# A change to a kernel

A Trainium2 kernel in Tile. Each change is traced through the code before it is run; then its result is given, and at the end why.

## The inputs

From the reference program:

~~~python
D_MODEL = 1024
BATCH = 1
SEQ = 256
DEPTH = 1
GRID_W = 64
CTX_LEN = 256
ATTN_WIDTH = 512
N_HEADS = 8
N_KV_HEADS = 2
HEAD_DIM = ATTN_WIDTH // N_HEADS
KV_REP = N_HEADS // N_KV_HEADS
KV_WIDTH = N_KV_HEADS * HEAD_DIM
CONV_WIDTH = D_MODEL - ATTN_WIDTH
CONV_HEADS = 8
CONV_K = 3
MIX_WIDTH = ATTN_WIDTH + CONV_WIDTH
IN_COLS = ATTN_WIDTH + 2 * KV_WIDTH + 3 * CONV_WIDTH
ROPE_THETA = 10000.0
ROPE_AXIS_DIM = HEAD_DIM // 2
ROPE_FREQS = ROPE_AXIS_DIM // 2
Q_BLOCK = 128
N_GROUPS = 4
EXPERTS_PER_GROUP = 8
N_EXPERTS = N_GROUPS * EXPERTS_PER_GROUP
TOP_K = 2
D_EXPERT = 768
MOE_BLOCK = 128
N_MOD = 6
EPS = 1e-6
N_META = 16
CHUNK = 128
PAD = CHUNK - N_META
RET_HEADS = 4
RET_DK = D_MODEL // RET_HEADS
RET_DV = 2 * RET_DK
SB_HEADS = D_MODEL // 64
SB_DH = 64
D_FF = -(-8 * D_MODEL // (3 * 256)) * 256
ROPE_BASE = 10000.0
NORM_EPS = 1e-6
GN_EPS = 1e-5
PROJ_WIDTH = sum(PROJ_SPLIT)
_drawn_inputs = setup_inputs
def setup_inputs(seed=0):
    out = dict(first_inputs(seed))
    for name, value in second_inputs(seed + 1).items():
        if name != "x":
            out[name + "_2"] = value
    return out
def setup_inputs(seed=0):
    import zlib
    import numpy as np
    out = dict(_drawn_inputs(seed))
    spreads = {}
    factors = {'norm1_g': 3.33,
     'q_norm_g': 8.0,
     'k_norm_g': 6.264,
     'attn_out_g': 4.248,
     'conv_out_g': 7.474,
     'norm2_g': 3.214,
     'norm_mix_post_2': 3.342,
     'norm_ffn_pre_2': 3.456,
     'norm_ffn_post_2': 4.617}
    for name, (base, spread) in spreads.items():
        noise = np.random.default_rng([zlib.crc32(name.encode()), seed]).standard_normal(out[name].shape)
        drawn = base * np.exp(spread * noise) if base else spread * noise
        out[name] = __import__('jax').numpy.asarray(drawn.astype(out[name].dtype))
    for name, factor in factors.items():
        out[name] = (out[name] * factor).astype(out[name].dtype)
    return out
~~~

## The kernel

This version passes the check below. Parts that the changes do not touch are left out, as marked.

~~~python
import math
from contextlib import ExitStack
import numpy as np
import concourse.bass as bass
import concourse.tile as tile
from concourse import mybir
from concourse._compat import with_exitstack
F32 = mybir.dt.float32
F32R = mybir.dt.float32r
BF = mybir.dt.bfloat16
AF = mybir.ActivationFunctionType
ALU = mybir.AluOpType
AX = mybir.AxisListType
PSUM = bass.MemoryType.PSUM
D = 1024
NE = 32
DE = 768
CAP = 32
EPS = 1e-6
GN_EPS = 1e-5
# ... lines 21 to 27 stand in the diff
    if at is None:
        sd, ss = sum(map(cost, dense)), sum(map(cost, steps))
        at, i, cd, cs = [], 0, cost(dense[0]), 0.0
        for st in steps:
            while i < len(dense) - 1 and cd / sd <= cs / ss:
                i += 1
                cd += cost(dense[i])
            at.append(i)
            cs += cost(st)
    j = 0
    while j < len(steps) and at[j] < 0:
        steps[j]()
        j += 1
    for i, d in enumerate(dense):
        d()
        while j < len(steps) and at[j] <= i:
            steps[j]()
            j += 1
    for st in steps[j:]:
        st()
def costs(c, f):
    f.cost = c
    return f
PK = {
# ... lines 52 to 58 stand in the diff
@with_exitstack
def block_pair_kernel(ctx: ExitStack, tc: tile.TileContext, A, out, dbg=None, stop=None):
    nc = tc.nc
    V, S, T, SP = nc.vector, nc.scalar, nc.tensor, nc.sync
# ... lines 63 to 66 left out
    const = ctx.enter_context(tc.tile_pool(name="const", bufs=1))
    mid_stack = ctx.enter_context(ExitStack())
    raw = ctx.enter_context(tc.tile_pool(name="raw", bufs=RB))
    hlp = [None, PIECE]
    PO = nc.gpsimd
    cnt = [0]
    def nm(s):
# ... lines 74 to 85 stand in the diff
        return ap.rearrange("p (k n) -> p k n", k=k)
    def split_w(ap, shape):
        n = int(np.prod(shape))
        h = hlp[0].tile([128, hlp[1]], F32R, tag="wh", name=nm("wh"))
        l = hlp[0].tile([128, hlp[1]], F32R, tag="wl", name=nm("wl"))
        hv, lv = h[:, :n], l[:, :n]
        if len(shape) == 2:
            hv, lv = kview(hv, shape[0]), kview(lv, shape[0])
        S.activation(hv, ap, AF.Copy)
        V.tensor_sub(lv, ap, hv)
        return hv, lv
# ... lines 97 to 101 left out
        for p, sh in PK[name]:
# ... lines 103 to 108 left out
    def rms_scale(pool, ss, m, n, P=128, eps=EPS):
# ... lines 110 to 112 left out
        t = pool.tile([P, m], F32, tag=f"rms_t{m}", name=nm("rt"), bufs=bf)
        V.tensor_scalar(v, ss, 1.0 / n, eps, op0=ALU.mult, op1=ALU.add)
        S.activation(t, v, AF.Ln)
        S.activation(r, t, AF.Exp, scale=-0.5)
        V.tensor_mul(t, r, r)
        V.tensor_mul(t, t, v)
        V.tensor_scalar(t, t, -0.5, 1.5, op0=ALU.mult, op1=ALU.add)
        V.tensor_mul(r, r, t)
        return r
# ... lines 122 to 129 stand in the diff
    gt2b = mid.tile([128, D], F32, tag="gt2b", name="gt2b")
    pkc = pk_load("pk_c", mid, PO)
    ss2 = mid.tile([128, 2], F32, tag="ss2", name="ss2")
    def t8(name):
        return mid.tile([128, 8, 256], F32, tag="T8", name=name, bufs=2)
    with ExitStack() as p1:
        big = p1.enter_context(tc.tile_pool(name="big", bufs=1, side="right"))
        sm = p1.enter_context(tc.tile_pool(name="sm", bufs=2, side="right"))
        hlp[:] = [p1.enter_context(tc.tile_pool(name="hl1", bufs=2, side="right")), PIECE]
        pq = p1.enter_context(tc.tile_pool(name="pq", bufs=8, space=PSUM))
        def bank(shape):
            t = pq.tile([128, 512], F32, tag="pq", name=nm("pq"))
            v = t[:shape[0], :int(np.prod(shape[1:]))]
            return kview(v, shape[1]) if len(shape) == 3 else v
        sc = sm.tile([128, 8, 2], F32, tag="sc", name="sc")
        S.activation(sc, cc, AF.Exp, scale=-1.0)
        V.tensor_scalar(sc, sc, 1.0, None, op0=ALU.add)
        V.reciprocal(sc, sc)
        cst = sm.tile([128, 8, 32], F32, tag="cst", name="cst", bufs=1)
        V.memset(cst, 0.0)
        V.tensor_mul(cst[:, :, 0:2], sc, cc)
        x_raw = {}
        def load_tok(src, name, keep):
            for t in range(2):
                xt = keep[:, t, :]
# ... lines 155 to 194 stand in the diff
                xnT[name] = t8("T" + name)
            dst, xt = xnT[name], x_raw[name, t]
            xn = sm.tile([128, D], F32, tag="xn", name=nm("xn"), bufs=1)
            ss = sm.tile([128, 1], F32, tag="ss", name=nm("ss"))
            S.activation(xn, xt, AF.Square, accum_out=ss)
            r = rms_scale(sm, ss, 1, D)
            V.tensor_scalar(xn, xt, r, None, op0=ALU.mult)
            xv = xn.rearrange("p (q j) -> p j q", j=8)
            for g in range(2):
                pt = bank([128, 4, 128])
                for j in range(4):
                    T.transpose(pt[:, j], xv[:, 4 * g + j], ident)
# ... lines 207 to 261 stand in the diff
                                         (hL["x"], wh, False, kk == 7)):
                        T.matmul(qk_ps[t], a[:, kk, tk], w[:, 0:512], start=st, stop=sp)
                        T.matmul(kv_ps[t], a[:, kk, tk], w[:, 512:768], start=st, stop=sp)
                    for a, w, st, sp in ((hH["c"], wh, kk == 0, False), (hH["c"], wl, False, False),
                                         (hL["c"], wh, False, kk == 7)):
                        T.matmul(kvc_ps[t], a[:, kk, tk], w[:, 512:768], start=st, stop=sp)
# ... lines 268 to 272 left out
        ssq = sm.tile([128, 24], F32, tag="ssq", name="ssq")
# ... lines 274 to 311 left out
        def k_T():
            pt = bank([128, 4, 128])
# ... lines 314 to 318 left out
        def q_T(t):
            def f():
                pt = bank([128, 4, 128])
                for b in range(4):
                    T.transpose(pt[:, b], qs[:, t, b * 128:(b + 1) * 128], ident)
                S.activation(qT[:, :, t * 128:(t + 1) * 128], pt, AF.Copy)
            return f
        cw, cog, aog, selh, selhT = (pkb[n] for n in ("conv_w", "conv_out_g", "attn_out_g", "selh", "selhT"))
        cv = big.tile([128, 4, 256], F32, tag="cv", name="cv")
# ... lines 328 to 331 left out
        def conv_unit(ch, w3):
            def f():
# ... lines 334 to 336 left out
                wh, wl = split_w(cvt["rv"][:, :, w3 * 128:(w3 + 1) * 128], (8, 128))
# ... lines 338 to 355 left out
        mHL = {}
        def head_sq(src, name):
            prs[name] = bank([8, 256])
            for b in range(4):
                sq = sm.tile([128, 256], F32, tag="cvq", name=nm("cvq"), bufs=1)
                S.activation(sq, src[:, b], AF.Square)
                T.matmul(prs[name], selh[:, b], sq, start=(b == 0), stop=(b == 3))
        def head_r(name):
            prs[name] = rms_scale(sm, prs[name], 256, 1, P=8)
        def head_norm(src, name, g, b0, b):
            if not mHL:
                mHL["H"] = big.tile([128, 8, 256], F32R, tag="Hc", name="mH")
                mHL["L"] = big.tile([128, 8, 256], F32R, tag="Lc", name="mL")
            mH, mL = mHL["H"], mHL["L"]
            pb = bank([128, 256])
            T.matmul(pb, selhT[:8, b], prs[name], start=True, stop=True)
            V.scalar_tensor_tensor(src[:, b], src[:, b], g[:, b:b + 1], pb, op0=ALU.mult, op1=ALU.mult)
            S.activation(mH[:, b0 + b], src[:, b], AF.Copy)
            V.tensor_sub(mL[:, b0 + b], src[:, b], mH[:, b0 + b])
        at = {}
        def sm_S(g, t, i):
            def f():
# ... lines 378 to 380 left out
                mx = sm.tile([128, 1], F32, tag="mx", name=nm("mx"), bufs=3)
# ... lines 382 to 391 left out
        def sm_T(g, t, i):
            def f():
                if i == 0:
                    at[g, t] = t8(nm("PT")).rearrange("p a n -> p (a n)").rearrange("p (b i q) -> p b i q", b=4, i=4)
                Pt = at[g, t, i]
                pt = bank([128, 4, 128])
                for b in range(4):
                    T.transpose(pt[:, b], Pt[:, b * 128:(b + 1) * 128], ident)
                if i % 2:
                    S.activation(at[g, t][:, :, i], pt, AF.Copy)
                else:
                    V.tensor_copy(at[g, t][:, :, i], pt)
            return f
        def sm_V(t):
            def f():
                if "aT" not in at:
                    at["aT"] = big.tile([128, 4, 256], F32, tag="qs", name="aT")
                po = bank([128, 4, 128])
                for b in range(4):
                    for g in range(2):
                        gp = slice(g * 64, (g + 1) * 64)
                        T.matmul(po[gp], vs[:, b, gp], at[g, t][:, b], start=(b == 0), stop=(b == 3),
                                 tile_position=(0, 64 * g))
                S.activation(at["aT"][:, :, t * 128:(t + 1) * 128], po, AF.Copy)
# ... lines 416 to 431 stand in the diff
        for n, hd in enumerate(heads + [None, None]):
            if hd:
                steps.append(sm_S(*hd))
            if n >= 2:
                hp = heads[n - 2]
                steps.append(sm_T(*hp))
                if hp[0] == 1 and hp[2] == 3:
# ... lines 439 to 471 stand in the diff
                V.tensor_mul(tm, pss[2 * t + n], gt1b[:, cs])
# ... lines 473 to 478 stand in the diff
    ps = moe_stack.enter_context(tc.tile_pool(name="ps", bufs=1, space=PSUM))
    def ps_(shape, n, bufs):
        t = ps.tile([128, n], F32, tag=f"ps{n}", name=nm("ps"), bufs=bufs)
        v = t[:shape[0], :int(np.prod(shape[1:]))]
        return kview(v, shape[1]) if len(shape) == 3 else v
    def ps1(shape):
        return ps_(shape, 512, 4)
    def ps2(shape):
        return ps_(shape, 1024, 2)
    W = mo.tile([128, 2, NE], F32, tag="W", name="W")
    W_over = mo.tile([128, 2, NE], F32, tag="W_over", name="W_over")
    cmax = mo.tile([128, 1], mybir.dt.int32, tag="cmax", name="cmax")
    rk2 = mo.tile([128, 2, NE], F32, tag="rk2", name="rk2")
    iom = pkc["iota_m"]
# ... lines 493 to 521 stand in the diff
            return ap[:, :, None].to_broadcast([128, 2, n])
# ... lines 523 to 530 stand in the diff
            V.tensor_tensor(oh, eq, bc(m2, n), op=ALU.is_equal)
            return oh
        gl = lg[:, :, 0:4]
        gm = small([2], "gm")
        ohg = first_max(gl, 4, "g", gm)
        ge = small([2, 4], "ge")
        V.tensor_sub(ge, gl, bc(gm, 4))
        S.activation(ge, ge, AF.Exp)
        gw = small([2], "gw")
        V.tensor_reduce(gw, ge, axis=AX.X, op=ALU.add)
# ... lines 541 to 555 left out
        V.tensor_scalar(w1, p2, 1.0, None, op0=ALU.add)
# ... lines 557 to 570 left out
        rp = ps1([128, 3, NE])
        T.matmul(rp[:, 0], tri, SELb[:, 0], start=True, stop=True)
        T.matmul(rp[:, 1], oneb, SELb[:, 0], start=True, stop=False)
        T.matmul(rp[:, 1], tri, SELb[:, 1], start=False, stop=True)
        T.matmul(rp[:, 2], oneb, SELb[:, 0], start=True, stop=False)
        T.matmul(rp[:, 2], oneb, SELb[:, 1], start=False, stop=True)
        rank = small([2, NE], "rank")
        V.tensor_copy(rank, rp[:, 0:2])
        cm = small([1], "cm")
        V.tensor_reduce(cm, rp[:, 2], axis=AX.X, op=ALU.max)
        V.tensor_copy(cmax, cm)
        V.scalar_tensor_tensor(W_over, rank, float(CAP), W, op0=ALU.is_ge, op1=ALU.mult)
        V.scalar_tensor_tensor(rk2, SEL, -4096.0, rank, op0=ALU.mult, op1=ALU.add)
    dump("W", W)
# ... lines 585 to 590 stand in the diff
        qs_ = slice(4 * q, 4 * q + 4)
        for t in range(2):
            V.tensor_tensor(P[:, t], iom[:, None, :].to_broadcast([128, 4, CAP]),
                            rk2[:, t, qs_, None].to_broadcast([128, 4, CAP]), op=ALU.is_equal)
            V.tensor_tensor(PW[:, t], P[:, t], W[:, t, qs_, None].to_broadcast([128, 4, CAP]), op=ALU.mult)
        px = ps2([128, 8, 128])
        for j in range(8):
# ... lines 598 to 604 stand in the diff
        for t in range(2):
            T.transpose(pw[:, t], PW[:, t].rearrange("p e s -> p (e s)"), ident)
        PWT = mw.tile([128, 2, 128], F32, tag="PWT", name=nm("PWT"), bufs=2)
        S.activation(PWT, pw, AF.Copy)
        return X, PWT
    last_silu = [None]
    def expert_in(X, el, sg, h):
        po = ps1([128, 384])
        for hf in range(2):
            gu = [kview(next_load(), 4) for _ in range(2)]
            for k in range(4):
                kk = 4 * hf + k
                for c in range(4):
                    T.matmul(po[32 * c:32 * c + 32], X[:, kk, el * 32:el * 32 + 32],
                             gu[c // 2][:, k, (c % 2) * 384:(c % 2) * 384 + 384], start=(kk == 0), stop=(kk == 7),
                             tile_position=(0, 32 * c))
# ... lines 621 to 623 left out
    def turn(h):
        hv = h.rearrange("p (q b) -> p b q", b=3)
        pt = ps1([128, 3, 128])
# ... lines 627 to 631 left out
    def expert_out(hT, e, Y):
        po = ps1([128, 256])
        for n in range(2):
            rv = kview(next_load(), 3)
            for b in range(3):
                for c in range(4):
                    T.matmul(po[32 * c:32 * c + 32], hT[:, b, (e % 2) * 64 + n * 32:(e % 2) * 64 + n * 32 + 32],
                             rv[:, b, c * 256:(c + 1) * 256], start=(n == 0 and b == 0), stop=(n == 1 and b == 2),
                             tile_position=(0, 32 * c))
        r0 = (e % 4) * 32
        for c in range(4):
            cs, p = slice(c * 256, (c + 1) * 256), slice(32 * c, 32 * c + 32)
            V.tensor_mul(Y[r0:r0 + 32, cs], po[p], gt2b[p, cs])
    def scatter(PWT, Y):
        for t in range(2):
# ... lines 647 to 649 left out
            V.tensor_add(x_sb[:, t], x_sb[:, t], po.rearrange("p n f -> p (n f)"))
    wg = A["w_gate"].rearrange("e (p j) f -> e p (j f)", j=8)
    wu = A["w_up"].rearrange("e (p j) f -> e p (j f)", j=8)
    wd = A["w_down"].rearrange("e (n p b) f -> e n p (b f)", n=2, b=3)
    chunks = []
    for e in range(NE):
        for hf in range(2):
            chunks += [w[e][:, hf * RN:(hf + 1) * RN] for w in (wg, wu)]
        if e >= 2:
            chunks += [wd[e - 2, n] for n in range(2)]
    chunks += [wd[e, n] for e in (NE - 2, NE - 1) for n in range(2)]
    ahead = []
# ... lines 662 to 675 stand in the diff
        with tc.For_i(0, NE, 1) as e:
            V.tensor_copy(wc[:, :, None], W_over[:, :, bass.ds(e, 1)])
            py = [ps2([128, 2, 512]) for _ in range(2)]
            for b in range(6):
                pg = []
                for w, wt in (("w_gate", wts[0]), ("w_up", wts[1])):
                    wv = kview(wt, 8)
                    SP.dma_start(wv, A[w][bass.ds(e, 1), :, b * 128:(b + 1) * 128]
                                 .rearrange("o (p j) f -> p (o j) f", j=8))
                    po = ps1([128, 256])
                    for k in range(8):
                        T.matmul(po, wv[:, k], xT[:, k], start=(k == 0), stop=(k == 7))
# ... lines 688 to 691 left out
                for t in range(2):
                    for n in range(2):
                        T.matmul(py[t][:, n], hb[:, t * 128:(t + 1) * 128], wts[0][:, n * 512:(n + 1) * 512],
                                 start=(b == 0), stop=(b == 5))
            for t in range(2):
                V.scalar_tensor_tensor(tm, py[t].rearrange("p n f -> p (n f)"), wc[:, t:t + 1], gt2b,
                                       op0=ALU.mult, op1=ALU.mult)
                V.tensor_add(x_sb[:, t], x_sb[:, t], tm)
# ... lines 700 to 702 left out
    def out_unit(e):
        q = e // 4
        expert_out(hTs[e // 2], e, Ys[:, q % 2])
# ... lines 706 to 712 stand in the diff
                    over_capacity()
    for e in range(NE):
        if e % 2 == 0:
            sg = mw.tile([128, 384], F32, tag="sg", name=nm("sg"), bufs=2)
            h = mw.tile([128, 384], F32, tag="h", name=nm("h"), bufs=2)
# ... lines 718 to 732 left out
    s2 = ctx.enter_context(tc.tile_pool(name="s2", bufs=1, reuse_waits="tile"))
    hlp[:] = [ctx.enter_context(tc.tile_pool(name="hl3", bufs=3, reuse_waits="tile")), PIECE]
    pp_pool = ctx.enter_context(tc.tile_pool(name="pp", bufs=8, space=PSUM, reuse_waits="tile"))
# ... lines 736 to 745 left out
    hT = s2.tile([128, 8, 272], F32R, tag="hH", name="h2H")
    hTl = s2.tile([128, 8, 272], F32R, tag="hL", name="h2L")
# ... lines 748 to 752 left out
    def s2_small(m, P=128):
        return s2.tile([128, m], F32, tag=f"s{m}", name=nm("s"), bufs=4)[:P]
    def to_T(xn, P, c0):
        for g in range(2):
            pt = pp([128, 4, P])
            for j in range(4):
                jj = 4 * g + j
# ... lines 760 to 773 left out
    for t in range(2):
# ... lines 775 to 782 left out
        r2 = rms_scale(s2, sa, 1, D)
        V.tensor_mul(r2, r2, r1)
        xn = s2.tile([128, D], F32, tag="junk", name=nm("xn"), bufs=2)
        V.scalar_tensor_tensor(xn, xt, r2, row_b, op0=ALU.mult, op1=ALU.mult)
        to_T(xn, 128, 16 + 128 * t)
        V.tensor_scalar(xt, xt, r1, None, op0=ALU.mult)
    dump("fb", x_sb)
    def proj_T(blk, x0, n, K=8, act=None, po=None):
        aH, aL = act if act else (hT, hTl)
        wh, wl = split_w(blk, (K, 128))
        po = pp([128, n]) if po is None else po
# ... lines 794 to 798 left out
    def proj_tok(blk, n, with_meta):
        po = [pp([128, n]) for _ in range(2)]
        pm = pp([64, n]) if with_meta else None
        def half(hf):
            for q in range(2):
                k0 = 4 * hf + 2 * q
                wh, wl = split_w(blk[:, k0:k0 + 2], (2, n))
                for k in range(2):
                    kk = k0 + k
                    f, l = kk == 0, kk == 7
                    for t in range(2):
                        tk = slice(16 + t * 128, 144 + t * 128)
# ... lines 811 to 813 left out
                    if with_meta:
                        ml = mst[:, kk].rearrange("p a b -> p (a b)")
                        T.matmul(pm, ml, wh[:, k], start=f, stop=False)
                        T.matmul(pm, ml, wl[:, k], start=False, stop=l)
        return po, pm, half
    def sigmoid(dst, src):
        S.activation(dst, src, AF.Exp, scale=-1.0)
        S.activation(dst, dst, AF.Ln, bias=1.0)
        S.activation(dst, dst, AF.Exp, scale=-1.0)
    yret = s2.tile([128, 8, 256], F32, tag="rows", name="yret")
    ysb = s2.tile([128, 8, 256], F32, tag="ysb", name="ysb")
    with ExitStack() as rs:
# ... lines 826 to 831 stand in the diff
            for i, (f0, f1, op) in enumerate(((c, s_, ALU.subtract), (s_, c, ALU.add))):
                t1 = rp.tile([128, 272], F32, tag="rt1", name=nm("rt1"))
                t2 = rp.tile([128, 272], F32, tag="rt2", name=nm("rt2"))
                V.tensor_mul(t1[:, :n], pa, f0)
                V.tensor_mul(t2[:, :n], pb, f1)
                V.tensor_tensor(o[:, i, :n], t1[:, :n], t2[:, :n], op=op)
        def ret_units(h):
            R = {}
            W = A["w_ret"][h]
# ... lines 841 to 863 left out
            def v(i, part):
                def f():
                    if part == 0:
                        R["v"] = proj_tok(tile_(1)[:, :, 128:384] if i == 0 else tile_(2), 256, True)
                    po, pm, half = R["v"]
                    half(part)
                    if part:
                        cs = slice(i * 256, (i + 1) * 256)
                        for t in range(2):
                            S.activation(R["vt"][:, t, cs], po[t], AF.Copy)
                        V.tensor_copy(R["vm"][:, cs], pm[32:64])
                        V.tensor_add(R["vm"][:, cs], R["vm"][:, cs], pm[0:32])
                return f
            def g(i, part):
                def f():
                    if part == 0:
                        R["g"] = proj_tok(tile_(3 + i), 256, False)
                    po, _, half = R["g"]
                    half(part)
                    if part:
                        for t in range(2):
                            d = R["sg"][:, t, i * 256:(i + 1) * 256]
                            sigmoid(d, po[t])
                            V.tensor_mul(d, d, po[t])
# ... lines 888 to 919 left out
                def f():
                    if t == 0:
                        R["yH"] = rp.tile([128, 4, 256], F32R, tag="yrH", name=nm("yrH"))
                        R["yL"] = rp.tile([128, 4, 256], F32R, tag="yrL", name=nm("yrL"))
                    pt = pp([128, 4, 128])
                    for b in range(4):
                        T.transpose(pt[:, b], R["y", t][:, b * 128:(b + 1) * 128], ident)
                    ts_ = slice(t * 128, (t + 1) * 128)
                    S.activation(R["yH"][:, :, ts_], pt, AF.Copy)
                    V.tensor_sub(R["yL"][:, :, ts_], pt, R["yH"][:, :, ts_])
                return f
            def ro(cb):
                def f():
                    if cb % 4 == 0:
                        R["ro"] = kview(load_raw(A["w_ret_out_2"][h, cb // 4], 2048), 4)
                    c0 = (cb % 4) * 128
                    po = proj_T(R["ro"][:, :, c0:c0 + 128], 0, 256, K=4, act=(R["yH"], R["yL"]))
                    if h == 0:
                        S.activation(yret[:, cb], po, AF.Copy)
                    else:
                        V.tensor_add(yret[:, cb], yret[:, cb], po)
# ... lines 941 to 960 left out
                def f():
                    if b == 0:
                        R["q"] = rp.tile([128, 2, 272], F32, tag="q", name=nm("sq"), bufs=2)
                    S.activation(R["q"][:, b, 0:256], proj_T(tile_(0)[:, :, b * 128:b * 128 + 128], 16, 256),
                                 AF.Copy, scale=0.125)
                return f
            def k(b):
                def f():
                    if b == 0:
                        R["k"] = rp.tile([128, 2, 272], F32, tag="k", name=nm("sk"), bufs=2)
                    blk = tile_(1)[:, :, 0:128] if b else tile_(0)[:, :, 256:384]
                    S.activation(R["k"][:, b], proj_T(blk, 0, 272), AF.Copy)
# ... lines 973 to 1031 left out
                def f():
                    if i == 0:
                        R["y"] = [pp([128, 256]) for _ in range(2)]
                    yp, e = R["y"][i // 2][hs(i)], R["e", i]
                    vc = slice(64 * i, 64 * i + 64)
                    T.matmul(yp, R["vt"][:, 0, vc], e[:, 0:256], start=True, stop=False)
                    T.matmul(yp[:, 128:256], R["vt"][:, 1, vc], e[:, 256:384], start=False, stop=False)
# ... lines 1039 to 1053 left out
                def f():
                    if cb == 0:
                        R["ro"] = kview(load_raw(A["w_sb_out_2"][g], 2048), 2)
                    po = proj_T(R["ro"][:, :, cb * 128:(cb + 1) * 128], 0, 256, K=2, act=(R["yH"], R["yL"]))
                    if g == 0:
                        S.activation(ysb[:, cb], po, AF.Copy)
                    else:
                        V.tensor_add(ysb[:, cb], ysb[:, cb], po)
# ... lines 1062 to 1067 left out
            def f():
                if i % 3 == 0:
                    n = min(3, 16 - i)
                    gt["t"] = kview(load_raw(A["w_gates"][:, i * 1024:(i + n) * 1024], n * 1024), 8)
                c0 = (i % 3) * 128
                po = proj_T(gt["t"][:, :, c0:c0 + 128], 16, 256)
                sg = s2.tile([128, D], F32, tag="junk", name=nm("gsg"), bufs=2)[:, 0:256]
                sigmoid(sg, po)
                y = (yret if i < 8 else ysb)[:, i % 8]
                V.tensor_mul(y, y, sg)
# ... lines 1078 to 1094 left out
    def tok_out(loads, K, aH, aL, x0):
        po = [[pp([128, 512]) for _ in range(2)] for _ in range(2)]
        kk = 0
        for src, kn in loads:
            rv = kview(load_raw(src, kn * 1024), kn)
            for k in range(kn):
                wh, wl = split_w(rv[:, k], (1024,))
                f, l = kk == 0, kk == K - 1
                for t in range(2):
                    tk = slice(x0 + t * 128, x0 + t * 128 + 128)
# ... lines 1105 to 1109 left out
    def add_normed(po, rg, t):
# ... lines 1111 to 1117 left out
        for n in range(2):
            cs = slice(n * 512, (n + 1) * 512)
# ... lines 1120 to 1131 left out
        po = tok_out([(A["w_out_2"][:, 0:3072], 3), (A["w_out_2"][:, 3072:6144], 3), (A["w_out_2"][:, 6144:8192], 2)],
                     8, mH, mL, 0)
# ... lines 1134 to 1142 left out
    with ExitStack() as rs:
# ... lines 1144 to 1163 left out
        po = tok_out(loads, NF, fH, fL, 0)
        for t in range(2):
            add_normed(po[t], row_a, t)
            for n in range(2):
                cs = slice(n * 512, (n + 1) * 512)
                SP.dma_start(out[t * 128:(t + 1) * 128, cs], x_sb[:, t, cs])
def pack(inputs):
    g = {k: np.asarray(v) for k, v in inputs.items()}
    f = np.float32
    P = {}
    P["x"] = g["x"].reshape(256, D)
    P["ctx"] = g["ctx"].reshape(256, D)
    P["cc"] = np.stack([g["c"].reshape(128, 8), g["c_ctx"].reshape(128, 8)], -1)
    wm = g["w_mod"].reshape(128, 8, 6, D)
    bm = g["b_mod"].reshape(6, D)
# ... lines 1179 to 1186 stand in the diff
    wq = wi[:, :, :512].reshape(128, 8, 8, 64)[:, :, hp].reshape(128, 8, 512)
    c0 = np.concatenate([wq, wi[:, :, 512:768]], 2)
    cvw = wi[:, :, 768:].reshape(128, 8, 3, 4, 128).transpose(3, 0, 1, 2, 4).reshape(4, 128, RN)
# ... lines 1190 to 1193 left out
    P["qkg"] = np.tile(np.stack([qg, qg[sw], kg, kg[sw]]), (128, 1, 1))
    P["conv_w"] = g["conv_w"].reshape(3, 4, 128).transpose(2, 1, 0)
    P["conv_out_g"] = g["conv_out_g"].reshape(4, 128).T
    P["attn_out_g"] = g["attn_out_g"].reshape(2, 4, 64).transpose(0, 2, 1).reshape(128, 4)
    wo = g["w_out"].reshape(2, 2, 4, 64, D)
# ... lines 1199 to 1205 stand in the diff
    for n in ("final_g", "norm_mix_post_2", "norm_ffn_post_2", "norm_mix_pre_2", "norm_ffn_pre_2"):
        P[n] = g[n].reshape(D)
    P["meta_tokens_2"] = g["meta_tokens_2"].reshape(16, D)
    def blocks(w):
        K, n = w.shape[1], w.shape[2] // 128
        return np.concatenate([w[:, :, i * 128:min(i + 3, n) * 128].reshape(128, -1) for i in range(0, n, 3)], 1)
    w2 = g["w_in_2"].reshape(8, 128, 11264).transpose(1, 0, 2)
    rq, rk, rv, rg, sq, sk, sv, ga, gb = np.split(w2, np.cumsum([1024, 1024, 2048, 2048, 1024, 1024, 1024, 1024]), axis=2)
    wr = []
# ... lines 1215 to 1239 left out
    lg = np.log1p(-(2.0 ** (-5.0 - np.arange(4, dtype=np.float64))))
# ... lines 1241 to 1255 left out
    P["rev8"] = np.tile(np.arange(8, 0, -1, dtype=f), (128, 1))
    P["iota_m"] = np.tile(np.arange(CAP, dtype=f) - f(4096), (128, 1))
# ... lines 1258 to 1272 left out
    sh = np.zeros((128, 4, 8), f)
# ... lines 1274 to 1278 left out
    for name, parts in PK.items():
        cols = []
        for p, sh in parts:
# ... lines 1282 to 1284 left out
        P[name] = np.concatenate(cols, 1)
# ... lines 1286 to 1302 left out
~~~

## The check

Each version is built for the chip and then run in the instruction-level simulator with its race detector on. The run must end, and the outputs must be finite and agree with the reference within bounds. A version can fail by a data race, a semaphore race, a deadlock, NaN or inf, wrong values, a read of memory that it has not written, or a refusal by the build. The simulator fills memory that was never written with NaN and refuses most reads of bytes that still belong to an earlier tile. Tile gives a tile its slot at its first write; tiles of one tag take their slots in the order in which the code first writes them, while other ready work may be reordered; a deadlock over slots is found when the kernel is built.

## Change 1, to the kernel above

~~~diff
--- before.py
+++ after.py
@@ -21,7 +21,7 @@
 PIECE = 1024
 RN = 3072
 RB = 6
-RB2 = 5
+RB2 = 6
 def weave(dense, steps, at=None):
     def cost(f):
         return getattr(f, "cost", 1.0)
@@ -52,7 +52,7 @@
     "pk_a": (("ident", (128,)), ("cc", (8, 2)), ("norm1_g", (8,)), ("bsel", (4, 32))),
     "pk_b": (("conv_w", (4, 3)), ("conv_out_g", (4,)), ("attn_out_g", (4,)), ("selh", (4, 8)), ("selhT", (4, 128)),
              ("cosF", (2, 64)), ("sinS", (2, 64)), ("qkg", (4, 64))),
-    "pk_c": (("w_rt", (8, 36)), ("rev8", (8,)), ("iota_m", (CAP,)), ("tri_lt", (128,))),
+    "pk_c": (("w_rt", (8, 64)), ("rev8", (8,)), ("iota_m", (CAP,)), ("tri_lt", (128,))),
     "pk_d": (("cosr", (272,)), ("sinr", (272,)), ("low_tri", (128,)), ("tri_lt", (128,)), ("low_tri_m", (128,)),
              ("ones_h", (4, 128))),
 }
@@ -74,12 +74,14 @@
         cnt[0] += 1
         return f"{s}_{cnt[0]}"
     extra = {"pool": None, "n": 0}
-    def load_raw(src, n=RN):
+    def raw_tile():
         pool = raw
         if extra["pool"]:
             pool = extra["pool"] if extra["n"] % (RB + RB2) >= RB else raw
             extra["n"] += 1
-        t = pool.tile([128, RN], F32, tag="raw", name=nm("raw"))
+        return pool.tile([128, RN], F32, tag="raw", name=nm("raw"))
+    def load_raw(src, n=RN):
+        t = raw_tile()
         SP.dma_start(t[:, :n], src)
         return t[:, :n]
     def kview(ap, k):
@@ -122,8 +124,6 @@
     S.preload_act_table_set("natural_log_exp_and_others")
     pk = pk_load("pk_a", const, SP)
     ident, cc, n1g, bsel = pk["ident"], pk["cc"], pk["norm1_g"], pk["bsel"][:4]
-    one = const.tile([128, 128], F32, tag="one", name="one")
-    V.memset(one, 1.0)
     x_sb = const.tile([128, 2, D], F32, tag="x_sb", name="x_sb")
     mid = mid_stack.enter_context(tc.tile_pool(name="mid", bufs=1, side="right"))
     c_raw = mid.tile([128, 2, D], F32, tag="AS", name="c_raw")
@@ -155,40 +155,45 @@
                 SP.dma_start(xt, src[t * 128:(t + 1) * 128, :])
                 x_raw[name, t] = xt
         modp, bm = {}, {}
+        hcs = [slice(0, 512), slice(512, 1024)]
         def bias_load(G, eng):
-            bm[G] = sm.tile([4, 512], F32, tag="bmod", name=nm("bmod"), bufs=1)
+            bm[G] = sm.tile([4, 256], F32, tag="bmod", name=nm("bmod"))
             eng.dma_start(bm[G], A["b_mod"][:, G])
         bias_load(0, SP)
         load_tok(A["x"], "x", x_sb)
         pkb = pk_load("pk_b", sm, PO)
-        def mod_unit(G, k):
+        def mod_unit(G, u):
             def f():
-                if k == 0:
-                    modp[G] = bank([128, 512])
+                if u == 0:
+                    modp[G] = bank([128, 256])
                     if G:
                         bias_load(G, PO)
                 po = modp[G]
-                rt = load_raw(A["w_mod"][G, k], 2048)
-                for c in range(4):
-                    pc, tp = po[32 * c:32 * c + 32], (0, 32 * c)
-                    if k == 0:
-                        T.matmul(pc, bsel[:, c], bm[G], start=True, stop=False, tile_position=tp)
-                for c in range(4):
-                    pc, tp = po[32 * c:32 * c + 32], (0, 32 * c)
-                    T.matmul(pc, cst[:, k], rt[:, c * 512:(c + 1) * 512], start=False, stop=(k == 7),
-                             tile_position=tp)
-                if k == 7:
-                    mr = sm.tile([128, 512], F32, tag="mrow", name=nm("mrow"), bufs=1)
+                kn = min(3, 8 - 3 * u)
+                rt = kview(load_raw(A["w_mod"][G][:, u * RN:u * RN + kn * 1024], kn * 1024), 4 * kn)
+                if u == 0:
+                    for c in range(4):
+                        T.matmul(po[32 * c:32 * c + 32], bsel[:, c], bm[G], start=True, stop=False,
+                                 tile_position=(0, 32 * c))
+                for k in range(kn):
+                    for c in range(4):
+                        T.matmul(po[32 * c:32 * c + 32], cst[:, 3 * u + k], rt[:, 4 * k + c], start=False,
+                                 stop=(3 * u + k == 7), tile_position=(0, 32 * c))
+                if u == 2:
+                    mr = sm.tile([128, 256], F32, tag="mrow", name=nm("mrow"))
                     V.tensor_copy(mr, po)
                     modp[G] = mr
-            return costs(0.9, f)
-        def mod_row(G, c, use):
+            return costs(1.5, f)
+        def mod_row(G, use):
             def f():
-                pb = bank([128, 512])
-                p = 32 * c
-                T.matmul(pb, one[p:p + 1], modp[G][p:p + 1], start=True, stop=True, tile_position=(p, 0))
-                use(pb)
-            return costs(0.9, f)
+                for hf in range(2):
+                    pb = bank([128, 512])
+                    for c in range(2):
+                        p = 32 * (2 * hf + c)
+                        T.matmul(pb[:, c * 256:(c + 1) * 256], ident[:, p:p + 1].to_broadcast([128, 128]), modp[G],
+                                 start=True, stop=True)
+                    use(pb, hcs[hf])
+            return costs(1.8, f)
         xnT = {}
         def norm_T(name, t):
             if t == 0:
@@ -207,55 +212,63 @@
                 S.activation(dst[:, 4 * g:4 * g + 4, t * 128:(t + 1) * 128], pt, AF.Copy)
         norm_T("x", 0)
         norm_T("x", 1)
-        for k in range(8):
-            if k == 4:
-                load_tok(A["ctx"], "c", c_raw)
-            mod_unit(0, k)()
+        def mod_cols(hf):
+            pcol = bank([128, 2, 128])
+            for jj in range(2):
+                T.transpose(pcol[:, jj], modp[hf][:, jj * 128:(jj + 1) * 128], ident)
+            cl = sm.tile([128, 2, 4, 2], F32, tag="cols", name=nm("cols"))
+            pv = pcol.rearrange("p j (c m) -> p c j m", c=4)
+            for i in range(2):
+                for b in range(2):
+                    V.tensor_copy(cl[:, 0, 2 * b:2 * b + 2, i], pv[:, b, :, i])
+                    V.scalar_tensor_tensor(cl[:, 1, 2 * b:2 * b + 2, i], pv[:, 2 + b, :, i], 1.0,
+                                           n1g[:, 4 * hf + 2 * b:4 * hf + 2 * b + 2], op0=ALU.add, op1=ALU.mult)
+            return cl
+        load_tok(A["ctx"], "c", c_raw)
+        for u in range(3):
+            mod_unit(0, u)()
         rt_q, rt_k = [sm.tile([128, 2, 2, 64], F32, tag=f"rt_{n}", name=f"rt_{n}", bufs=1) for n in "qk"]
         for i, tb in enumerate((rt_q, rt_k)):
             for j, src in enumerate((pkb["cosF"], pkb["sinS"])):
                 V.tensor_mul(tb[:, j], src, pkb["qkg"][:, 2 * i + j, None, :].to_broadcast([128, 2, 64]))
         norm_T("c", 0)
         norm_T("c", 1)
-        pcol = bank([128, 4, 128])
-        for jj in range(4):
-            T.transpose(pcol[:, jj], modp[0][:, jj * 128:(jj + 1) * 128], ident)
-        cols = sm.tile([128, 4, 4, 2], F32, tag="cols", name="cols", bufs=1)
-        pcv = pcol.rearrange("p j (c m) -> p c j m", c=4)[:, :, :, 0:2]
-        V.tensor_copy(cols[:, 0:2], pcv[:, 0:2])
-        for i in range(2):
-            V.scalar_tensor_tensor(cols[:, 2:4, :, i], pcv[:, 2:4, :, i], 1.0,
-                                   n1g.rearrange("p (c j) -> p c j", c=2), op0=ALU.add, op1=ALU.mult)
-        cols = cols.rearrange("p c j m -> p (c j) m")
+        cols = {}
         AS = mid.tile([128, 2, D], F32, tag="AS", name="AS")
         A2b, sh2b = AS[:, 0], AS[:, 1]
         n2g = sm.tile([128, D], F32, tag="xn", name="n2g", bufs=1)
-        hcs = [slice(0, 512), slice(512, 1024)]
         def use_copy(dst):
-            return lambda pb: S.activation(dst(), pb, AF.Copy)
-        def use_scale(cs):
-            def f(pb):
-                V.scalar_tensor_tensor(A2b[:, cs], pb, 1.0, n2g[:, cs], op0=ALU.add, op1=ALU.mult)
-            return f
+            return lambda pb, cs: S.activation(dst()[:, cs], pb, AF.Copy)
+        def use_scale(pb, cs):
+            V.scalar_tensor_tensor(A2b[:, cs], pb, 1.0, n2g[:, cs], op0=ALU.add, op1=ALU.mult)
         hH, hL = {}, {}
         for name in ("x", "c"):
             hH[name] = big.tile([128, 8, 256], F32R, tag="H" + name, name="H" + name)
             hL[name] = big.tile([128, 8, 256], F32R, tag="L" + name, name="L" + name)
-        def modulate(k):
-            for i, name in enumerate(("x", "c")):
-                src = xnT[name][:, k]
-                S.activation(hH[name][:, k], src, AF.Identity, bias=cols[:, k, i:i + 1], scale=cols[:, 8 + k, i:i + 1])
-                V.tensor_scalar(src, src, cols[:, 8 + k, i:i + 1], cols[:, k, i:i + 1], op0=ALU.mult, op1=ALU.add)
-                V.tensor_sub(hL[name][:, k], src, hH[name][:, k])
+        def modulate(k, name):
+            i = ("x", "c").index(name)
+            src, cl = xnT[name][:, k], cols[k // 4]
+            sh, sc_ = cl[:, 0, k % 4, i:i + 1], cl[:, 1, k % 4, i:i + 1]
+            S.activation(hH[name][:, k], src, AF.Identity, bias=sh, scale=sc_)
+            V.tensor_scalar(src, src, sc_, sh, op0=ALU.mult, op1=ALU.add)
+            V.tensor_sub(hL[name][:, k], src, hH[name][:, k])
         qk_ps = [bank([128, 512]) for _ in range(2)]
         kv_ps = [bank([128, 256]) for _ in range(2)]
         kvc_ps = [bank([128, 256]) for _ in range(2)]
         for hf in range(2):
             rt = kview(load_raw(A["w_in"][0][:, hf * RN:(hf + 1) * RN]), 4)
+            if hf:
+                for u in range(3):
+                    mod_unit(1, u)()
+            ahead_w = [split_w(rt[:, k], (768,)) for k in range(1)]
+            cols[hf] = mod_cols(hf)
             for k in range(4):
                 kk = 4 * hf + k
-                modulate(kk)
-                wh, wl = split_w(rt[:, k], (768,))
+                modulate(kk, "x")
+                wh, wl = ahead_w.pop(0)
+                if k < 3:
+                    ahead_w.append(split_w(rt[:, k + 1], (768,)))
+                modulate(kk, "c")
                 for t in range(2):
                     tk = slice(t * 128, (t + 1) * 128)
                     for a, w, st, sp in ((hH["x"], wh, kk == 0, False), (hH["x"], wl, False, False),
@@ -416,16 +429,14 @@
             return f
         PO.dma_start(n2g, bcast_row(A["norm2_g"], D))
         gt1 = {}
-        def gt1_tile(i):
+        def gt1_tile():
             if not gt1:
                 gt1["t"] = big.tile([128, D], F32, tag="Lx", name="gt1b")
-            return gt1["t"][:, hcs[i]]
-        row_units = [mod_unit(1, k) for k in range(8)]
-        row_units += [mod_row(1, i, use_copy(lambda i=i: gt1_tile(i))) for i in range(2)]
-        row_units += [mod_row(1, 2 + i, use_copy(lambda i=i: sh2b[:, hcs[i]])) for i in range(2)]
-        row_units += [mod_unit(2, k) for k in range(8)]
-        row_units += [mod_row(2, i, use_scale(hcs[i])) for i in range(2)]
-        row_units += [mod_row(2, 2 + i, use_copy(lambda i=i: gt2b[:, hcs[i]])) for i in range(2)]
+            return gt1["t"]
+        row_units = []
+        for G, use in ((3, use_copy(lambda: sh2b)), (4, use_scale), (5, use_copy(lambda: gt2b))):
+            row_units += [mod_unit(G, u) for u in range(3)] + [mod_row(G, use)]
+        g1_units = [mod_unit(2, u) for u in range(3)] + [mod_row(2, use_copy(gt1_tile))]
         conv_units = [conv_unit(ch, w3) for ch in range(4) for w3 in range(3)]
         heads = [(g, t, i) for t in range(2) for g in range(2) for i in range(4)]
         steps = []
@@ -439,33 +450,22 @@
                     steps.append(sm_V(hp[1]))
         prep = [k_sq, q_sq, norms, k_rope, k_T, q_rope(0), q_T(0), q_rope(1), q_T(1)]
         dense = []
-        for c, m in zip([conv_units[i:i + 3] for i in range(0, 12, 3)], [row_units[i:i + 3] for i in range(0, 12, 3)]):
-            for x, y in zip(c, m):
-                dense += [x, y]
-        dense += [lambda: head_sq(cv, "c")] + row_units[12:14] + [lambda: head_r("c")] + row_units[14:16]
-        dense += [lambda b=b: head_norm(cv, "c", cog, 4, b) for b in range(4)] + row_units[16:]
+        for i, c in enumerate(conv_units):
+            dense += [c] + row_units[i:i + 1]
+        dense += [lambda: head_sq(cv, "c"), g1_units[0], lambda: head_r("c"), g1_units[1]]
+        dense += [lambda b=b: head_norm(cv, "c", cog, 4, b) for b in range(4)] + g1_units[2:]
         weave(dense, prep + steps)
         gt1b = gt1["t"]
         pss = [bank([128, 512]) for _ in range(4)]
         wo = {}
-        def w_out(kk):
-            def f():
-                if kk % 3 == 0:
-                    kn = min(3, 8 - kk)
-                    wo["t"] = kview(load_raw(A["w_out"][:, kk * 1024:(kk + kn) * 1024], kn * 1024), kn)
-                wh, wl = split_w(wo["t"][:, kk % 3], (1024,))
-                kb = (kk + 4) % 8
-                for t in range(2):
-                    tk = slice(t * 128, (t + 1) * 128)
-                    for a, w, st, sp in ((mHL["H"], wh, kk == 0, False), (mHL["H"], wl, False, False),
-                                         (mHL["L"], wh, False, kk == 7)):
-                        for n in range(2):
-                            T.matmul(pss[2 * t + n], a[:, kb, tk], w[:, n * 512:(n + 1) * 512], start=st, stop=sp)
-            return f
-        weave([w_out(kk) for kk in range(8)],
-              [lambda: head_sq(at["aT"], "a"), lambda: head_r("a")] +
-              [lambda b=b: head_norm(at["aT"], "a", aog, 0, b) for b in range(4)], [-1, 0, 1, 1, 2, 2])
-        for t in range(2):
+        def w_out_mm(kk, w_, t):
+            tk = slice(t * 128, (t + 1) * 128)
+            wh, wl = w_
+            for a, w, st, sp in ((mHL["H"], wh, kk == 0, False), (mHL["H"], wl, False, False),
+                                 (mHL["L"], wh, False, kk == 7)):
+                for n in range(2):
+                    T.matmul(pss[2 * t + n], a[:, (kk + 4) % 8, tk], w[:, n * 512:(n + 1) * 512], start=st, stop=sp)
+        def x_new(t):
             for n in range(2):
                 cs = hcs[n]
                 tm = sm.tile([128, 512], F32, tag="ropt", name=nm("tm"), bufs=1)
@@ -473,6 +473,25 @@
                 V.tensor_add(x_sb[:, t, cs], x_sb[:, t, cs], tm)
             sq = sm.tile([128, D], F32, tag="xn", name=nm("sq"), bufs=1)
             S.activation(sq, x_sb[:, t], AF.Square, accum_out=ss2[:, t:t + 1])
+        def w_out(kk):
+            def f():
+                if kk % 3 == 0:
+                    kn = min(3, 8 - kk)
+                    wo["t"] = kview(load_raw(A["w_out"][:, kk * 1024:(kk + kn) * 1024], kn * 1024), kn)
+                w = split_w(wo["t"][:, kk % 3], (1024,))
+                for t in range(2):
+                    if kk == 6:
+                        wo["w"] = w
+                    elif kk == 7:
+                        w_out_mm(6, wo["w"], t)
+                        w_out_mm(7, w, t)
+                        x_new(t)
+                    else:
+                        w_out_mm(kk, w, t)
+            return f
+        weave([w_out(kk) for kk in range(8)],
+              [lambda: head_sq(at["aT"], "a"), lambda: head_r("a")] +
+              [lambda b=b: head_norm(at["aT"], "a", aog, 0, b) for b in range(4)], [-1, 0, 1, 1, 2, 2])
         dump("xnew", x_sb)
     moe_stack = ctx.enter_context(ExitStack())
     mo = moe_stack.enter_context(tc.tile_pool(name="mo", bufs=1))
@@ -493,29 +512,33 @@
     hx2 = t8("hx2").rearrange("p a b -> p (a b)").rearrange("p (t d) -> p t d", t=2)
     with ExitStack() as rs:
         ro = rs.enter_context(tc.tile_pool(name="ro", bufs=1, side="right"))
-        r2 = rms_scale(ro, ss2, 2, D)
         wr, rev, trif = pkc["w_rt"], pkc["rev8"], pkc["tri_lt"]
         tri = ro.tile([128, 128], BF, tag="tri", name="tri")
         V.tensor_copy(tri, trif)
         oneb = ro.tile([128, 128], BF, tag="oneb", name="oneb")
         V.memset(oneb, 1.0)
         hx2T = ro.tile([128, 8, 256], F32, tag="hx2T", name="hx2T")
+        lgp = [ps1([64, 128]) for _ in range(2)]
+        lp = ps1([128, 2, 64])
+        lgT = ro.tile([64, 2, 128], F32, tag="lgT", name="lgT")
+        lg = ro.tile([128, 2, 36], F32, tag="lg", name="lg")
         for t in range(2):
-            V.scalar_tensor_tensor(hx2[:, t], x_sb[:, t], r2[:, t:t + 1], A2b, op0=ALU.mult, op1=ALU.mult)
+            r2 = rms_scale(ro, ss2[:, t:t + 1], 1, D)
+            V.scalar_tensor_tensor(hx2[:, t], x_sb[:, t], r2, A2b, op0=ALU.mult, op1=ALU.mult)
             V.tensor_add(hx2[:, t], hx2[:, t], sh2b)
             xv = hx2[:, t].rearrange("p (q j) -> p j q", j=8)
             pt = ps2([128, 8, 128])
             for j in range(8):
                 T.transpose(pt[:, j], xv[:, j], ident)
             for g in range(2):
-                S.activation(hx2T[:, 4 * g:4 * g + 4, t * 128:(t + 1) * 128], pt[:, 4 * g:4 * g + 4], AF.Copy)
+                (S.activation if g else V.tensor_copy)(hx2T[:, 4 * g:4 * g + 4, t * 128:(t + 1) * 128],
+                                                       pt[:, 4 * g:4 * g + 4], *([AF.Copy] if g else []))
+            for j in range(8):
+                T.matmul(lgp[t], wr[:, j], hx2T[:, j, t * 128:(t + 1) * 128], start=(j == 0), stop=(j == 7))
+            V.tensor_copy(lgT[:, t], lgp[t])
+            T.transpose(lp[:, t], lgT[:, t], ident[:64, :64])
+            V.tensor_copy(lg[:, t], lp[:, t, 0:36])
         dump("hx2", hx2)
-        lp = ps1([128, 2, 36])
-        for t in range(2):
-            for j in range(8):
-                T.matmul(lp[:, t], hx2T[:, j, t * 128:(t + 1) * 128], wr[:, j], start=(j == 0), stop=(j == 7))
-        lg = ro.tile([128, 2, 36], F32, tag="lg", name="lg")
-        V.tensor_copy(lg, lp)
         def small(shape, name, dt=F32):
             return ro.tile([128] + shape, dt, tag=name, name=name)
         def bc(ap, n):
@@ -523,8 +546,8 @@
         def first_max(vals, n, name, mx):
             V.tensor_reduce(mx, vals, axis=AX.X, op=ALU.max)
             eq = small([2, n], name + "q")
-            V.tensor_tensor(eq, vals, bc(mx, n), op=ALU.is_ge)
-            V.tensor_tensor(eq, eq, rev[:, None, 8 - n:].to_broadcast([128, 2, n]), op=ALU.mult)
+            for t in range(2):
+                V.scalar_tensor_tensor(eq[:, t], vals[:, t], mx[:, t:t + 1], rev[:, 8 - n:], op0=ALU.is_ge, op1=ALU.mult)
             m2 = small([2], name + "m")
             V.tensor_reduce(m2, eq, axis=AX.X, op=ALU.max)
             oh = small([2, n], name + "o")
@@ -585,6 +608,7 @@
     mw = moe_stack.enter_context(tc.tile_pool(name="mw", bufs=1, reuse_waits="tile"))
     extra["pool"] = moe_stack.enter_context(tc.tile_pool(name="raw2", bufs=RB2, reuse_waits="tile"))
     NQ = NE // 4
+    Xs = t8("Xs").rearrange("p a n -> p (a n)").rearrange("p (q a n) -> p q a n", q=2, a=8)
     def gather(q):
         P = mw.tile([128, 2, 4, CAP], F32, tag="P", name=nm("P"), bufs=2)
         PW = mw.tile([128, 2, 4, CAP], F32, tag="PW", name=nm("PW"))
@@ -598,7 +622,7 @@
             for t in range(2):
                 xv = hx2[:, t].rearrange("p (q j) -> p j q", j=8)
                 T.matmul(px[:, j], xv[:, j], P[:, t].rearrange("p e s -> p (e s)"), start=(t == 0), stop=(t == 1))
-        X = mw.tile([128, 8, 128], F32, tag="X", name=nm("X"), bufs=2)
+        X = Xs[:, q % 2]
         S.activation(X[:, 0:4], px[:, 0:4], AF.Copy)
         V.tensor_copy(X[:, 4:8], px[:, 4:8])
         pw = ps1([128, 2, 128])
@@ -662,14 +686,14 @@
     def next_load():
         return ahead.pop(0) if ahead else load_raw(chunks.pop(0))
     def over_capacity():
-        xT = t8("ovx")
+        xT = kview(raw_tile()[:, :2048], 8)
         for t in range(2):
             xv = hx2[:, t].rearrange("p (q j) -> p j q", j=8)
             pt = ps2([128, 8, 128])
             for j in range(8):
                 T.transpose(pt[:, j], xv[:, j], ident)
             V.tensor_copy(xT[:, :, t * 128:(t + 1) * 128], pt)
-        wts = [mw.tile([128, 1024], F32, tag=f"ow{i}", name=f"ow{i}") for i in range(2)]
+        wts = [raw_tile()[:, :1024] for i in range(2)]
         tm = wts[0]
         hb = mw.tile([128, 256], F32, tag="ovh", name="ovh")
         wc = mw.tile([128, 2], F32, tag="wc", name="wc")
@@ -706,7 +730,7 @@
         if e % 4 == 3:
             scatter(groups.pop(q)[1], Ys[:, q % 2])
             if q == NQ // 2 - 1:
-                for _ in range(min(RB + RB2, len(chunks))):
+                for _ in range(RB + RB2 - 3):
                     ahead.append(load_raw(chunks.pop(0)))
                 top = nc.values_load(cmax[0:1, 0:1], min_val=0, max_val=256)
                 with tc.If(top > CAP):
@@ -826,6 +850,8 @@
         rp = rs.enter_context(tc.tile_pool(name="rp", bufs=1, reuse_waits="tile"))
         pkd = pk_load("pk_d", rp, PO)
         cosr, sinr, lt, ut, ltm, onh = (pkd[n] for n in ("cosr", "sinr", "low_tri", "tri_lt", "low_tri_m", "ones_h"))
+        one = rp.tile([128, 128], F32, tag="one", name="one")
+        V.memset(one, 1.0)
         mask2 = ut[:, None, :].to_broadcast([128, 2, 128])
         def rot(pa, pb, c0, n, o):
             c, s_ = cosr[:, c0:c0 + n], sinr[:, c0:c0 + n]
@@ -1179,8 +1205,12 @@
     perm = (np.arange(128)[None, :] * 8 + np.arange(8)[:, None]).reshape(-1)
     wm = np.concatenate([wm[:, :, :2][..., perm], wm[:, :, 2:]], 2)
     bm = np.concatenate([bm[:2][:, perm], bm[2:]], 0)
-    P["w_mod"] = wm.reshape(128, 8, 3, 2048).transpose(2, 1, 0, 3)
-    P["b_mod"] = bm.reshape(3, 4, 512).transpose(1, 0, 2)
+    def halves(w):
+        w = w.reshape(w.shape[:-2] + (6, 4, 256))
+        first = [np.concatenate([w[..., 0, 2 * i:2 * i + 2, :], w[..., 1, 2 * i:2 * i + 2, :]], -2) for i in range(2)]
+        return np.stack(first + [w[..., i, :, :] for i in range(2, 6)], -3)
+    P["w_mod"] = halves(wm).transpose(2, 0, 1, 3, 4).reshape(6, 128, 8192)
+    P["b_mod"] = halves(bm).transpose(1, 0, 2)
     P["norm1_g"] = g["norm1_g"].reshape(128, 8)
     wi = g["w_in"].reshape(128, 8, 2304)
     hp = [0, 4, 1, 5, 2, 6, 3, 7]
@@ -1199,7 +1229,7 @@
     wo = np.stack([wo[1].reshape(4, 128, D), wo[0].transpose(1, 0, 2, 3).reshape(4, 128, D)])
     P["w_out"] = wo.reshape(8, 128, D).transpose(1, 0, 2).reshape(128, 8192)
     P["norm2_g"] = g["norm2_g"].reshape(D)
-    P["w_rt"] = np.concatenate([g["w_group"].reshape(128, 8, 4), g["w_router"].reshape(128, 8, 32)], 2)
+    P["w_rt"] = np.concatenate([g["w_group"].reshape(128, 8, 4), g["w_router"].reshape(128, 8, 32), np.zeros((128, 8, 28), f)], 2)
     P["w_gate"] = g["w_gate"].reshape(NE, D, DE)
     P["w_up"] = g["w_up"].reshape(NE, D, DE)
     P["w_down"] = g["w_down"].reshape(NE, DE, D)
~~~

### Trace

1. The hunks, in order.
   - RB2 goes 5 to 6, and w_rt is padded to 64 columns.
   - `raw_tile` is split out of `load_raw`. `one` leaves const.
   - mod_unit now has 3 units of up to 3 k each, 256 columns per chunk, and six G. bmod and mrow become double.
   - mod_row uses a broadcast column of ident.
   - mod_cols builds the shift and scale columns per half. The w_in loop splits one k ahead and runs G=1 inside hf=1.
   - row_units, g1_units and the dense list are reordered. w_out defers kk=6, and x_new runs inside kk=7.
   - The router computes transposed logits. first_max uses a fused op.
   - X becomes halves of one T8 tile. over_capacity takes three raw tiles, and 9 loads are issued ahead.
   - `one` reappears in the later rp. pack gets `halves` and a padded w_rt.

2. Layout of w_mod. wm is (128,8,6,1024), and `halves` views it as (128,8,6,4,256). `first[i]` has shape (128,8,4,256): two shift chunks, then two scale chunks. Stacking at -3 gives (128,8,6,4,256), and the transpose and reshape give (6,128,8192) with column k*1024+c*256.
   - mod_unit u=0 reads columns 0:3072, k=0..2. u=1 reads 3072:6144. u=2 has kn=2 and reads 6144:8192.
   - `rt[:, 4 * k + c]` is chunk c of 256. `cst[:, 3 * u + k]` ends at 7, where stop is set.
   - b_mod becomes (4,6,256), and `A["b_mod"][:, G]` is [4,256], matching bm.
   - G=2..5 are the original rows 2..5: gate1, shift2, scale2, gate2. The uses match.

3. Accumulation flags. Each c starts with the bsel matmul in its own 32-partition quadrant. The Trainium skill's PSUM page limits a `first_mm` clear to the bank times the quadrants written, so the four groups do not disturb each other. All 128 rows are written, because cst is zeroed to 32 columns.

4. mod_row: does `ident[:, p:p+1].to_broadcast([128, 128])` select the right row? out[m,n] = sum over k of ident[k,p]*modp[k,n] = modp[p,n], with p=32*(2*hf+c), the x row. Rows 2..31 are finite, so the zero weights add no NaN. The second start in the bank clears bits but no data, and the first 256 columns are already complete. The operand steps 0 along the free dimension and one row in dim 0, so partitions stay legal.

5. mod_cols. The transpose of modp[hf] columns jj*128 gives partition p and free index 32c+m. Position 512*hf+256*b+128*jj+p is k=4hf+2b+jj under perm. It is written to `cl[:, 0, 2b+jj, i]` and read as `cl[:, 0, k % 4]` from cols[k // 4]. The n1g slice 4hf+2b matches, and scale takes chunk 2+b. The scalar_tensor_tensor has one PSUM input only.

6. Could the w_in loop hang on wh/wl with two slots?
   - k=0: w0 is split, then w1, then the matmuls of w0 are issued.
   - k=1: w2 takes w0's slot, whose readers are already written.
   - k=3 adds none. At hf=1, w0' waits on w2, whose matmuls are earlier.
   - On ScalarE the split of k+2 waits for the matmuls of k, which need there modulate x of k, the split of k and modulate c of k, all earlier in the queue. No cycle.

7. PSUM banks there: six accumulators first written at hf=0 k=0, then the G=1 bank, then pcol. That is eight of eight, and the G=1 bank is freed by its copy. The raw loads are three for G=0, two for w_in and three for G=1. The seventh reuses the first G=0 tile, already consumed.

8. The weave. row_units has 3*(3+1)=12 entries and conv_units 12, so each index pairs. g1_units has 4: [0], [1], then [2:]. Held at once are one modp bank, prs, and short ones, below eight. gt1b takes tag Lx at g1_units[3], after hL["x"] was last read in the conv units. n2g is read by use_scale before the sq tile of tag xn is written.

9. w_out. At kk=6 the split is stored; at kk=7 the second split takes w5's slot, and w6 keeps the other. Per t, kk 6 and then 7 run, with stop on the last L product, and x_new reads pss[2t], pss[2t+1]. PE's t=1 products go to pss[2] and pss[3], other banks. gt1b is bound before this weave.

10. Router. `lgp[t]` is wr[:, j] (K=128, M=64) against [128,128], giving [64,128]. lgT is copied out, and the transpose with ident[:64,:64] gives [128,64]; 36 columns are read. Columns 36..63 come from zero weights.
    - lp holds t=0 and t=1 in one bank: can the transpose for t=1 collide with the copy of t=0? Tile orders any same-bank pair of two engines within a tensor, so that closes.
    - pt is two banks. VectorE reads columns 0:512 and ScalarE 512:1024, separate banks.
    - first_max computes (vals>=mx)*rev per t, with mx [128,1]; the same values as before.

11. Xs. T8 has two slots. The order is x, c, four PT, hx2, Xs, so hx2 and Xs hold both slots and ovx is gone. 2048 columns split as (2,8,128). gather(q+2) overwrites the half of q; a two-slot X needed the same ordering, and the tile's access history orders the reuse.

12. over_capacity. Selection is n % 12 >= 6. Nine loads take N..N+8, and the three raw tiles N+9..N+11. Any 12 consecutive values give six per pool, so every one has a slot while the nine wait unread. Earlier raw tiles have had their readers written.
    - wts are first written inside For_i, as are the po and py tiles that reuse slots there.
    - xT is written over all 2048 columns before the matmuls. Each weight tile is loaded before use.
    - chunks still has far more than 9 entries at e=15, so dropping the min is safe.

13. Space in the expert phase: raw2 +12288; X -8192; ow0, ow1 -8192; w_rt +896; one -512. Net -3712 bytes. In p1, bmod, mrow and cols keep their sums; w_rt less one adds 384 bytes, and that total cannot be formed.

14. `one` in rp is memset before the later units. Its unprinted users cannot be seen; the printed user, mod_row, no longer needs it.

15. No fault followed from the printed lines. The riskiest new access is over_capacity's three raw tiles beside the nine unread loads, closed by `range(RB + RB2 - 3)`, 9+3=12 slots. The residual risk lies in unprinted users of `one` and the small growth in p1. The forecast is a pass.

Verdict before the run: it passes the check (chance of passing: 83 in 100).

### Result

The version passed the check.

## Why change 1 passed

A near version deadlocked:

~~~text
DeadlockException: Deadlock detected!
Tile PW_627_4413 (needed by I-4415, InstTensorTensor from kernel.py::617) is waiting for a slot of tag 'PW' of pool 'mw' (bufs=1); all of that tag's slots are held by PW_580_4055.
Tile ovx_3579 (needed by I-3578, BassTileConditionalBlock from kernel.py::734) is waiting for a slot of tag 'raw' of pool 'raw' (bufs=6); only 5 of that tag's slots are held (by raw_530_3554, raw_531_3556, raw_532_3558, raw_533_3560, raw_534_3562), but this control-flow block can't start until as many are free as its body uses.
[cut]
~~~

From that version to this one:

~~~diff
--- before.py
+++ after.py
@@ -75,10 +75,12 @@
         return f"{s}_{cnt[0]}"
     extra = {"pool": None, "n": 0}
-    def load_raw(src, n=RN):
+    def raw_tile():
         pool = raw
         if extra["pool"]:
             pool = extra["pool"] if extra["n"] % (RB + RB2) >= RB else raw
             extra["n"] += 1
-        t = pool.tile([128, RN], F32, tag="raw", name=nm("raw"))
+        return pool.tile([128, RN], F32, tag="raw", name=nm("raw"))
+    def load_raw(src, n=RN):
+        t = raw_tile()
         SP.dma_start(t[:, :n], src)
         return t[:, :n]
@@ -685,5 +687,5 @@
         return ahead.pop(0) if ahead else load_raw(chunks.pop(0))
     def over_capacity():
-        xT = kview(raw.tile([128, RN], F32, tag="raw", name="ovx")[:, :2048], 8)
+        xT = kview(raw_tile()[:, :2048], 8)
         for t in range(2):
             xv = hx2[:, t].rearrange("p (q j) -> p j q", j=8)
@@ -692,5 +694,5 @@
                 T.transpose(pt[:, j], xv[:, j], ident)
             V.tensor_copy(xT[:, :, t * 128:(t + 1) * 128], pt)
-        wts = [raw.tile([128, RN], F32, tag="raw", name=f"ow{i}")[:, :1024] for i in range(2)]
+        wts = [raw_tile()[:, :1024] for i in range(2)]
         tm = wts[0]
         hb = mw.tile([128, 256], F32, tag="ovh", name="ovh")
~~~

The weak place is `over_capacity()`, whose body sits under `tc.If(top > CAP)` while nine unread loads made by `for _ in range(RB + RB2 - 3)` hold raw slots.

The rule comes from the message: a control-flow block "can't start until as many are free as its body uses". The body needs three raw tiles at once: `xT` and the two `wts`.

The near version took all three by `raw.tile(...)`, outside the rotation. At the stop, `raw_530` to `raw_534` held five of the six slots of pool 'raw'. One was free, three were needed, and the five could be freed only by expert work after the block. The `PW` wait printed beside it is likely downstream; the message is cut.

Here `raw_tile()` serves the loads and the body from the one counter `extra["n"]`. Nine loads and three body tiles are twelve consecutive counts, and `extra["n"] % (RB + RB2) >= RB` with RB = RB2 = 6 gives six to each pool from any starting phase. With five loads in `raw` and so four in `raw2`, the body takes one and two. Both pools come out exactly full, so the block can start.

The near version's other lines match in the hunks listed, so drawing the body's tiles from the counter is what removes this wait.

On a chip. No chip run of this version is shown, and a pass in the simulator leaves that open.

The trace in hindsight. The forecast was right. Step 12 decided it: "Any 12 consecutive values give six per pool" recounts correctly, 9 + 3 = 12 against 6 + 6 slots, and it is the very property that the near version lacked.



The chunk list totals 192, so step 12's remark that more than nine remain holds. Step 13's net of -3712 bytes recounts.

Step 12's "Earlier raw tiles have had their readers written" and step 14's users of `one` rested partly on left-out lines. The pass settles both for the build and the simulator, along with the p1 space total that step 13 could not form.

To carry over. When a conditional body draws tiles from pools that prefetched loads also fill, count the slots free in each pool at the block's start, not just their sum, for the phase at which the rotation stands. Taking loads and body tiles from one rotation counter keeps the split even when their number equals the total of slots.
